# A change to a kernel

A Trainium2 kernel in raw Bass. Each change is traced through the code before it is run; then its result is given, and at the end why.

## The inputs

From the reference program:

~~~python
D_MODEL = 1024
BATCH = 1
SEQ = 512
DEPTH = 2
DEC_BATCH = 8
DEC_SEQ = 16
PAST_LEN = 1024
CHUNK = 64
N_MIXERS = 2
N_ATTN = (DEPTH + 1) // 2
N_GMLP = DEPTH // 2
N_HEADS = 8
HEAD_DIM = D_MODEL // N_HEADS
N_KV_HEADS = 2
ROPE_FRAC_DIV = 4
ROPE_THETA = 500000.0
N_IDX_HEADS = 8
IDX_DIM = 64
TOPK_MAX = 256
Q_BLOCK = 128
O_Q = N_HEADS * HEAD_DIM
O_K = O_Q + N_KV_HEADS * HEAD_DIM
O_V = O_K + N_KV_HEADS * HEAD_DIM
O_QI = O_V + N_IDX_HEADS * IDX_DIM
O_KI = O_QI + IDX_DIM
ATTN_PROJ = O_KI + N_IDX_HEADS
D_GM = D_MODEL
GM_GROUPS = 8
GM_CHUNK = 128
D_FF = 2816
CONV_W = 3
PLE_DIM = 256
EPS = 1e-6
NEG_INF = -1e30
kernel_name = 'hybrid_dsa_gmlp_streaming_step'
_drawn_inputs = setup_inputs
def setup_inputs(seed: int = 0) -> dict:
    key = jax.random.key(seed)
    ks = jax.random.split(key, 32)
    f32 = jnp.float32
    def nrm(k, shape, scale):
        return jax.random.normal(k, shape, f32) * scale
    def gain(k, shape):
        return 1.0 + 0.05 * jax.random.normal(k, shape, f32)
    return {
        'x_prompt': nrm(ks[0], (BATCH, SEQ, D_MODEL), 1.0),
        'x_sample': nrm(ks[1], (DEC_BATCH, DEC_SEQ, D_MODEL), 1.0),
        'cache_k': nrm(ks[2], (N_ATTN, DEC_BATCH, PAST_LEN, N_KV_HEADS, HEAD_DIM), 1.0),
        'cache_v': nrm(ks[3], (N_ATTN, DEC_BATCH, PAST_LEN, N_KV_HEADS, HEAD_DIM), 1.0),
        'cache_kidx': nrm(ks[4], (N_ATTN, DEC_BATCH, PAST_LEN, IDX_DIM), 1.0),
        'state_ffn_conv': nrm(ks[5], (DEPTH, DEC_BATCH, CONV_W - 1, 2 * D_FF), 1.0),
        'p_prompt': nrm(ks[6], (DEPTH, BATCH, SEQ, PLE_DIM), 1.0),
        'p_sample': nrm(ks[7], (DEPTH, DEC_BATCH, DEC_SEQ, PLE_DIM), 1.0),
        'norm_mix': gain(ks[8], (DEPTH, D_MODEL)),
        'attn_w_in': nrm(ks[9], (N_ATTN, D_MODEL, ATTN_PROJ), D_MODEL ** -0.5),
        'attn_q_norm': gain(ks[10], (N_ATTN, HEAD_DIM)),
        'attn_k_norm': gain(ks[11], (N_ATTN, HEAD_DIM)),
        'attn_w_out': nrm(ks[12], (N_ATTN, N_HEADS * HEAD_DIM, D_MODEL), (N_HEADS * HEAD_DIM) ** -0.5),
        'gmlp_w_in': nrm(ks[13], (N_GMLP, D_MODEL, 2 * D_GM), D_MODEL ** -0.5),
        'gmlp_v_norm': gain(ks[14], (N_GMLP, D_GM)),
        'gmlp_w_spatial': nrm(ks[15], (N_GMLP, GM_GROUPS, GM_CHUNK, GM_CHUNK), GM_CHUNK ** -0.5),
        'gmlp_b_spatial': gain(ks[16], (N_GMLP, GM_GROUPS, GM_CHUNK)),
        'gmlp_w_out': nrm(ks[17], (N_GMLP, D_GM, D_MODEL), D_GM ** -0.5),
        'norm_ffn': gain(ks[18], (DEPTH, D_MODEL)),
        'ffn_w_up': nrm(ks[19], (DEPTH, D_MODEL, 2 * D_FF), D_MODEL ** -0.5),
        'ffn_conv_w': nrm(ks[20], (DEPTH, CONV_W, 2 * D_FF), CONV_W ** -0.5),
        'ffn_conv_b': nrm(ks[21], (DEPTH, 2 * D_FF), 0.01),
        'ffn_w_down': nrm(ks[22], (DEPTH, D_FF, D_MODEL), D_FF ** -0.5),
        'norm_ple': gain(ks[23], (DEPTH, D_MODEL)),
        'ple_w_gate': nrm(ks[24], (DEPTH, D_MODEL, D_MODEL), D_MODEL ** -0.5),
        'ple_w_proj': nrm(ks[25], (DEPTH, PLE_DIM, D_MODEL), PLE_DIM ** -0.5),
    }
def setup_inputs(seed=0):
    import zlib
    import numpy as np
    out = dict(_drawn_inputs(seed))
    spreads = {}
    factors = {'attn_q_norm': 6.177, 'ffn_conv_b': 6.374, 'norm_ple': 5.291, 'gmlp_b_spatial': 2.678}
    for name, (base, spread) in spreads.items():
        noise = np.random.default_rng([zlib.crc32(name.encode()), seed]).standard_normal(out[name].shape)
        drawn = base * np.exp(spread * noise) if base else spread * noise
        out[name] = __import__('jax').numpy.asarray(drawn.astype(out[name].dtype))
    for name, factor in factors.items():
        out[name] = (out[name] * factor).astype(out[name].dtype)
    return out
~~~

## The kernel

This version passes the check below. Parts that the changes do not touch are left out, as marked.

~~~python
from contextlib import ExitStack
import concourse.bass as bass
from concourse import mybir
F32, F32R, BF16 = mybir.dt.float32, mybir.dt.float32r, mybir.dt.bfloat16
ACT = mybir.ActivationFunctionType
ALU = mybir.AluOpType
AX = mybir.AxisListType.X
P = 128
D = 1024
KC = D // P
TP, NB, TQ = 512, 8, 16
TS = NB * TQ
T = TP + TS
TT = T // P
PAST = 1024
KEYS = PAST + TQ
H, G, R = 8, 2, 4
# ... lines 18 to 22 left out
PC = 2
WU = 256
CONV_ROOM = 7424
EPS = 1e-6
SCALE = float(P) ** -0.5
NEG = -1e30
TAKEN = -3e38
# ... lines 30 to 38 stand in the diff
def counts(keys):
    return {k: n + 1 for n, k in enumerate(keys)}
def phases():
    out = [("qkv", [KC] * 9), ("attn_out", [KC] * 4)]
    for l in range(2):
        if l:
            out += [("gmlp_v", [KC] * 4), ("gmlp_u", [KC] * 4), ("gmlp_out", [KC] * 4)]
        for q, n in enumerate(PARTS):
# ... lines 47 to 49 left out
PH = phases()
UNITS = [(name, i, k) for name, ks in PH for i, k in enumerate(ks)]
# ... lines 52 to 54 left out
QI, KI, Q, KU, V = (0, 2), 1, 3, 7, 8
ZSTART = [ZQI, ZKI, ZQI + WU, ZQ, ZQ + WU, ZQ + 2 * WU, ZQ + 3 * WU, ZK, ZV]
INDEX_AFTER = 2
WKI = ZEND - ZKI
# ... lines 59 to 64 left out
def bass_hybrid_step(nc, weights, xT_in, pT_in, gains_in, qkgain_in, rope_in, ident_in, onehot_in, qeq_in,
                     keyT_in, val_in, kidxT_in, pastT_in, convw_in, vgain_in, spat_in, spat_s_in, sbias_in,
                     yT_out, k_out, v_out, ki_out, gv_out, conv_out):
    with ExitStack() as ctx:
        def sb(name, shape, dt=F32, stack=ctx):
            return stack.enter_context(nc.sbuf_tensor(name, shape, dt))
        def sem(name):
            return ctx.enter_context(nc.semaphore(name))
        with ExitStack() as ix:
# ... lines 74 to 76 left out
            bias_s = sb("bias_s", [P, KEYS], BF16, ix)
# ... lines 78 to 96 left out
        ident = sb("ident", [P, P])
        ident_b = sb("ident_b", [P, P], BF16)
        ones = sb("ones", [P, P])
        eps = sb("eps", [P, 1])
# ... lines 101 to 105 left out
        warm = sb("warm", [P, 1])
        at = ExitStack()
        qT = sb("qT", [P, H, T], F32, at)
        kT = sb("kT", [P, G, T], F32, at)
        vtok = sb("vtok", [P, TT, G * P], F32, at)
        qiT = sb("qiT", [P, HI // 2, TP], F32, at)
        q_smp = sb("q_smp", [P, NB, H * TQ], F32, at)
        qi_two = sb("qi_two", [P, NB // 2, P], F32, at)
        kiT = sb("kiT", [P, T], F32, at)
# ... lines 115 to 120 stand in the diff
        z = [sb(f"z{i}", [P, TT, WU], F32, pj) for i in range(2)]
        zs = sb("zs", [P, TT, WU], F32, pj)
        z_ki = sb("z_ki", [P, T], F32, pj)
        head_sq = z_ki[:, 0:P]
        rope = sb("rope", [P, TT, 48], F32, pj)
        qkgain = sb("qkgain", [P, 2, P], F32, pj)
        hstat = sb("hstat", [P, 3, TT * 2], F32, pj)
        rope_q = sb("rope_q", [P, 4, TT, 16], F32, pj)
        q_scale = sb("q_scale", [P, 1], F32, pj)
# ... lines 130 to 134 left out
        key_b = [sb(f"key_b{i}", [P, G, KEYS], F32, ad) for i in range(KV)]
        val_b = [sb(f"val_b{i}", [P, 9, G * P], F32, ad) for i in range(KV)]
        bias_p = [bias_p0] + [sb(f"bias_p{j}", [P, (j + 1) * P], BF16, ad) for j in range(1, 4)]
        onehot = sb("onehot", [P, NB * P], BF16, ad)
        probs = [sb(f"probs{i}", [P, KEYS], F32, ad) for i in range(2)]
# ... lines 140 to 154 left out
        a_hi = sb("a_hi", [P, KC, T], F32R)
        a_lo = sb("a_lo", [P, KC, T], F32R)
# ... lines 157 to 186 left out
        psum = ctx.enter_context(nc.psum_tensor("psum", [P, 8, 512], F32))
        flat = psum[:, :, :].rearrange("p b c -> p (b c)")
        NU = len(UNITS)
        FIRST = {name: BASE[name] for name, _ in PH}
# ... lines 191 to 204 left out
        product, n_product = sem("product"), counts([(u, j) for u in range(NU) for j in range(products_of[u])])
# ... lines 206 to 208 left out
        op_hi, n_op_hi = sem("op_hi"), counts(op_keys)
# ... lines 210 to 229 left out
        head_rms, n_head_rms = sem("head_rms"), counts(range(Q, V))
        head_inv, n_head_inv = sem("head_inv"), counts(range(Q, V))
        head_normed, n_head_normed = sem("head_normed"), counts(range(Q, V))
        z_done, n_z_done = sem("z_done"), counts(range(V))
        turned, n_turned = sem("turned"), counts([(i, e) for i in range(V) for e in range(1 if i == KI else 2)])
        turned_out, n_turned_out = sem("turned_out"), counts(list(n_turned))
        s_kout = sem("s_kout")
        s_vout = sem("s_vout")
# ... lines 238 to 253 left out
        w_rows_ready, n_w_rows_ready = sem("w_rows_ready"), counts([0])
        w_rows_turned, n_w_rows_turned = sem("w_rows_turned"), counts([0])
        w_sel_ready, n_w_sel_ready = sem("w_sel_ready"), counts([0])
        sel_done, n_sel_done = sem("sel_done"), counts(range(NB // 2))
# ... lines 258 to 267 stand in the diff
        exp_done, n_exp_done = sem("exp_done"), counts(range(NA))
        sum_inverse, n_sum_inverse = sem("sum_inverse"), counts(range(NA))
        pt_ready, n_pt_ready = sem("pt_ready"), counts(range(NA))
        pt_taken, n_pt_taken = sem("pt_taken"), counts(range(NA))
        out_ready, n_out_ready = sem("out_ready"), counts(range(NA))
        out_taken, n_out_taken = sem("out_taken"), counts(range(NA))
        o_scaled, n_o_scaled = sem("o_scaled"), counts(range(NA))
        o_turned, n_o_turned = sem("o_turned"), counts(range(NA))
        s_key = [sem(f"s_key{i}") for i in range(KV)]
        s_val = [sem(f"s_val{i}") for i in range(KV)]
        key_new, n_key_new = sem("key_new"), counts(range(NB))
# ... lines 279 to 309 left out
        def bank2(j, w):
            return psum[:, 2 * j:2 * j + 2, 0:w]
# ... lines 312 to 315 left out
        def f32(ap):
            return ap.bitcast(F32)
        def padded(ap, n):
# ... lines 319 to 324 stand in the diff
            eng.wait_ge(s_kout, 32)
        def lower_part(eng, u):
            if u in by_pool:
                eng.wait_ge(w_lo_pool, n_w_lo_pool[u])
            else:
                eng.wait_ge(w_lo_ready, n_w_lo_ready[u])
        @block.sync
        def _(sp):
# ... lines 333 to 347 left out
            sp.dma_start(ident[:, :], ident_in).then_inc(s_const, 16)
# ... lines 349 to 356 left out
            def load_kidx(m):
                for r in range(2):
                    rows = slice(DI * r, DI * r + DI)
                    sp.dma_start(kidx_b[m % 2][rows, 0:PAST], kidxT_in[m + 4 * r][rows]).then_inc(s_kidx[m % 2], 16)
# ... lines 361 to 363 left out
                load_unit(u)
            for m in range(2, NB // 2):
                sp.wait_ge(idx_s_ready, n_idx_s_ready[m - 2, 2, 1])
# ... lines 367 to 383 stand in the diff
            for l in range(2):
                if l:
                    sp.wait_ge(pads, n_pads[0, FC - 1])
                    sp.dma_start(pastT[:, :, :], pastT_in[:, 1]).then_inc(s_past, 16)
                first_ple = FIRST[f"ple{l}"]
                for u in range(done, first_ple):
# ... lines 390 to 393 left out
                    name, i, _ = UNITS[u - 1]
# ... lines 395 to 412 left out
        def index_pe(pe, turn):
# ... lines 414 to 451 left out
            for m in range(NB // 2):
                for c, (k0, w) in enumerate(chunks(KEYS)):
                    samples(m, c, k0, w)
                    if m:
                        sel(m - 1, c, k0, w)
                    if c:
# ... lines 458 to 506 stand in the diff
                                            ident[:, :])
                last.then_inc(pt_ready, 1)
            def weigh(s):
                kind, a, h = att[s]
                pe.wait_ge(pt_taken, n_pt_taken[s])
                if s >= 2:
                    pe.wait_ge(out_taken, n_out_taken[s - 2])
                o = psum[:, 6 + s % 2, :]
                if kind == "p":
                    for i in range(a + 1):
                        last = pe.matmul(o[:, 0:P], probsT[s % 2][:, i, :],
                                         vtok[:, i, P * (h // R):P * (h // R) + P], start=(i == 0), stop=(i == a))
                else:
                    pe.wait_ge(s_val[a % KV], 32 * (a // KV + 1))
                    for i in range(9):
                        m = P if i < 8 else TQ
                        for g in range(G):
                            last = pe.matmul(o[64 * g:64 * g + 64, 0:P], probsT[s % 2][0:m, i, 64 * g:64 * g + 64],
                                             val_b[a % KV][0:m, i, P * g:P * g + P], start=(i == 0), stop=(i == 8))
                last.then_inc(out_ready, 1)
            def turn_rows(s):
                pe.wait_ge(o_scaled, n_o_scaled[s])
# ... lines 529 to 542 stand in the diff
                if u - 1 in by_proj:
                    pe.wait_ge(proj_ready, n_proj_ready[int(UNITS[u - 1][0][3]), KC - 2 + j])
                elif u - 1 in by_act:
# ... lines 546 to 576 stand in the diff
                wl = w_lo(u)[:, 0:KC * w].rearrange("p (k c) -> p k c", k=KC)
                if u:
                    lower_part(pe, u)
                for j, tiles in enumerate((range(4), (4,))):
                    free(u, j)
                    if u == INDEX_AFTER + 1 and j:
                        pe.wait_ge(relu_p_ready, len(n_relu_p_ready))
                    if ready and j == 0:
                        for k in range(KC):
# ... lines 586 to 593 left out
                            for t in tiles:
                                out = psum[:, t // 2, WU * (t % 2):WU * (t % 2) + w]
                                for n, (x, ww) in enumerate(((hi, wh), (hi, wl), (lo, wh))):
                                    last = pe.matmul(out, x[:, k, P * t:P * t + P], ww[:, k, :],
                                                     start=(k == 0 and n == 0 and t % 2 == 0),
                                                     stop=(k == KC - 1 and n == 2 and t % 2 == 1),
                                                     skip_group_check=True)
                        last.then_inc(product, 1)
# ... lines 602 to 609 left out
                    last.then_inc(product, 1)
                    extra(u, j)
            def product_ki(u, hi, lo):
                wh = w_hi(u)[:, 0:KC * WKI].rearrange("p (k c) -> p k c", k=KC)
                wl = w_lo(u)[:, 0:KC * WKI].rearrange("p (k c) -> p k c", k=KC)
# ... lines 615 to 621 left out
                last.then_inc(product, 1)
# ... lines 623 to 628 left out
                last.then_inc(product, 1)
                extra(u, 1)
            def product_proj(u, l):
                wh = w_hi(u)[:, 0:PC * D].rearrange("p (k c) -> p k c", k=PC)
                wl = w_lo(u)[:, 0:PC * D].rearrange("p (k c) -> p k c", k=PC)
                lower_part(pe, u)
                pe.wait_ge(p_lo_ready, n_p_lo_ready[l])
                for c in range(KC):
# ... lines 637 to 646 left out
                    last.then_inc(product, 1)
# ... lines 648 to 677 left out
            def extra(u, j):
                name, i, _ = UNITS[u]
# ... lines 680 to 684 left out
                if name == "qkv" and i == KI + 1 and j == 0:
# ... lines 686 to 688 left out
                    pe.transpose(psum[:, 7, 0:P], w_rows[:, :], ident[:, :]).then_inc(w_rows_turned, 1)
# ... lines 690 to 700 left out
            def mix(n):
# ... lines 702 to 707 left out
                for t in range(TT):
                    o = 2048 + 1024 * (n % 2) + P * t
                    last = pe.matmul(flat[:, o:o + P], v_tok[:, t, P * n:P * n + P], spat[n % 2][:, t // 4, :],
                                     start=True, stop=True)
                last.then_inc(mix_ready, 1)
            def operand(stage):
                return lambda k: pe.wait_ge(op_lo, n_op_lo[stage, k])
            for i in range(9):
                if i == KI:
                    product_ki(i, a_hi_0, a_lo_0)
                else:
# ... lines 719 to 727 stand in the diff
                        product_a(FIRST["gmlp_v"] + i, a_hi, a_lo, operand("mix1") if i == 0 else None)
                    for i in range(4):
                        product_b(FIRST["gmlp_u"] + i, a_hi, a_lo, T // 2)
                    for i in range(4):
                        product_b(FIRST["gmlp_out"] + i, g_hi, g_lo, T // 2, operand("gate") if i == 0 else None)
                for q, n in enumerate(PARTS):
                    for i in range(n):
                        product_b(FIRST[f"up{l}{q}"] + i, up_hi[l], up_lo[l], 256,
                                  operand(f"ffn{l}") if q == i == 0 else None)
# ... lines 737 to 767 left out
        def take_scores_act(act):
            act.wait_ge(score_min, n_score_min[0])
            act.activation(score_s[:, :], flat[:, 2048:2048 + KEYS], ACT.Identity, bias=found[:, 0:1]).then_inc(score_taken, 1)
        def attention_act(act, split_hi):
            after_projection(act)
            def turn_out_probs(s):
                kind, a, h = att[s]
                act.wait_ge(pt_ready, n_pt_ready[s])
                if s >= 2:
# ... lines 777 to 783 stand in the diff
                    act.activation(probsT[s % 2][0:TQ, 8, :], flat[0:TQ, 2560:2688], ACT.Copy).then_inc(pt_taken, 1)
            def take_out(s):
                kind, a, h = att[s]
                act.wait_ge(out_ready, n_out_ready[s])
                if kind == "s" and a + KV < NB:
                    b = a + KV
                    act.dma_start(val_b[b % KV][:, 0:8, :], val_in[b]).then_inc(s_val[b % KV], 16)
                    act.dma_start(val_b[b % KV][0:TQ, 8, :], vtok[TQ * b:TQ * b + TQ, TT - 1, :]).then_inc(s_val[b % KV], 16)
                o = psum[:, 6 + s % 2, 0:P]
                act.wait_ge(sum_inverse, n_sum_inverse[s])
                act.activation(o_row[s % 2][:, :], o, ACT.Copy, scale=stat[:, 3, s:s + 1]).then_inc(o_scaled, 1)
            def take_turned(s):
                kind, a, h = att[s]
                act.wait_ge(o_turned, n_o_turned[s])
                o = psum[:, 6 + s % 2, P:2 * P]
                if kind == "p":
                    act.activation(qT[:, h, P * a:P * a + P], o, ACT.Copy).then_inc(out_taken, 1)
                else:
                    act.activation(qT[:, :, TP + TQ * a:TP + TQ * a + TQ], o.rearrange("p (h q) -> p h q", q=TQ), ACT.Copy)\
                       .then_inc(out_taken, 1)
            for s in range(NA + 3):
# ... lines 805 to 817 stand in the diff
                if s >= 3:
                    take_turned(s - 3)
                if 2 <= s < NA + 2:
                    take_out(s - 2)
        def gated_mlp_act(act, split_hi, root_col, root_row, operand_hi, square_x):
            for i in range(4):
# ... lines 824 to 830 left out
                for j, tiles in enumerate((range(4), (4,))):
                    act.wait_ge(product, n_product[u, j])
# ... lines 833 to 845 left out
            act.activation(rcol[:, 6, :], rcol[:, 5, :], ACT.Sqrt, bias=eps[:, 0:1], scale=1.0 / D).then_inc(v_rms, 1)
# ... lines 847 to 860 left out
        def _(act):
# ... lines 862 to 864 left out
            def split_hi(u):
# ... lines 866 to 869 left out
                if u >= 2:
                    act.wait_ge(product, n_product[u - 2, products_of[u - 2] - 1])
                act.activation(w_hi(u)[:, 0:n], w_raw[u % 2][:, 0:n], ACT.Copy).then_inc(w_hi_ready, 1)
            def operand_hi(stage, n, dst, src, gain=None):
                act.activation(dst[:, n, :], src, ACT.Copy, scale=1.0 if gain is None else gains[:, gain, n:n + 1])\
                   .then_inc(op_hi, 1)
# ... lines 876 to 880 left out
            def root_row(norm):
                act.wait_ge(row_sum, n_row_sum[norm])
                act.activation(rms[:, :].rearrange("p (a t) -> p a t", a=2), psum[:, 6:8, 0:T // 2], ACT.Sqrt,
                               bias=eps[:, 0:1], scale=1.0 / D).then_inc(row_rms, 1)
# ... lines 885 to 888 left out
            for n in range(KC):
                act.wait_ge(x_load[n], 16)
                operand_hi("mix0", n, a_hi_0, xT[:, n, :], 0)
                if n == 0:
                    act.wait_ge(s_w0, 16)
                    act.activation(w_hi(0)[:, 0:WU * KC // 2], w_raw[0][:, 0:WU * KC // 2], ACT.Copy).then_inc(w0_hi, 1)
# ... lines 895 to 905 left out
            act.activation(ident_b[:, :], ident[:, :], ACT.Copy).then_inc(s_const, 16)
# ... lines 907 to 915 left out
            def project(i):
# ... lines 917 to 926 left out
                if i == KI:
                    act.wait_ge(product, n_product[i, 0])
                    act.activation(halves(z_ki[0:WKI, :]), psum[0:WKI, 0:2, 0:T // 2], ACT.Copy).then_inc(free_act, 1)
                    act.wait_ge(product, n_product[i, 1])
# ... lines 931 to 937 left out
                for j, tiles in enumerate((range(4), (4,))):
                    act.wait_ge(product, n_product[i, j])
# ... lines 940 to 963 left out
            def turn_out(i, e):
                if (i, e) in n_turned:
                    act.wait_ge(turned, n_turned[i, e])
                    src = flat[:, 2048 + 1024 * e:2048 + 1024 * e + T]
# ... lines 968 to 976 left out
                    elif i in QI:
                        pair = i + e
                        act.activation(qiT[:, pair, :], src[:, 0:TP], ACT.Copy)
                        for half in range(2):
                            a, c = DI * half, DI * half + TQ * pair
                            for r in range(2):
                                last = act.activation(qi_two[DI * r:DI * r + DI, :, c:c + TQ],
                                                      src[a:a + DI, TP + 64 * r:TP + 64 * r + 64]
                                                      .rearrange("p (m q) -> p m q", q=TQ), ACT.Copy)
                    else:
# ... lines 987 to 1001 stand in the diff
                    act.wait_ge(free_dve, n_free_dve[FIRST["attn_out"] + i, n % 2])
                    operand_hi("ffn0", n, g_hi, xT[:, n, :], 1)
                    square_x("ffn0", n)
            for l in range(2):
                if l:
                    gated_mlp_act(act, split_hi, root_col, root_row, operand_hi, square_x)
                for q, np_ in enumerate(PARTS):
                    for i in range(np_):
# ... lines 1010 to 1028 left out
                        if i == 0 and q:
                            act.wait_ge(product, n_product[LAST[f"down{l}{q - 1}"], 1])
                        if i == 0 and not q:
                            act.wait_ge(product, n_product[LAST["gmlp_out" if l else "attn_out"], 1])
                        act.activation(hid_hi[l][:, i, :], hidden[:, :], ACT.Copy).then_inc(h_hi, 1)
                    for i in range(4):
                        split_hi(FIRST[f"down{l}{q}"] + i + 1)
                        if q == len(PARTS) - 1:
# ... lines 1037 to 1039 left out
                            for n in (2 * i, 2 * i + 1):
                                act.wait_ge(free_dve, n_free_dve[FIRST[f"down{l}{q}"] + i, n % 2])
                                square_x(f"ple{l}", n)
                                if n == 0:
                                    act.wait_ge(product, n_product[LAST[f"up{l}{q}"], 1])
                                operand_hi(f"ple{l}", n, up_hi[l], xT[:, n, :], 2 if l == 0 else 5)
                def take_proj(n):
                    act.wait_ge(product, n_product[FIRST[f"ple{l}"], n])
# ... lines 1048 to 1082 left out
        def mask_steps(dve, link):
            last = f32(guess[:, 0:1])
            def count_above():
                dve.tensor_scalar(found_eq[:, :], score_s[:, :], last, None, ALU.is_equal)
                link(dve.tensor_scalar(bias_s[:, :], score_s[:, :], last, 0.0, ALU.is_gt, ALU.add,
                                       accum_out=found[:, 2:3]))
            def rank_equal():
                dve.tensor_tensor_scan(found_rank[:, :], found_eq[:, :], found_eq[:, :], 0.0, ALU.add, ALU.bypass)
                link(dve.tensor_scalar(found[:, 3:4], found[:, 2:3], -1.0, float(TOPK_S), ALU.mult, ALU.add))
            def take_equal():
                link(dve.scalar_tensor_tensor(out=found_eq[:, :], in0=found_rank[:, :], scalar=found[:, 3:4],
                                              in1=found_eq[:, :], op0=ALU.is_le, op1=ALU.mult))
            def hide_samples():
# ... lines 1096 to 1102 stand in the diff
            def inverse_sum(s):
                dve.wait_ge(exp_done, n_exp_done[s])
                dve.reciprocal(stat[:, 3, s:s + 1], stat[:, 2, s:s + 1]).then_inc(sum_inverse, 1)
            def row_max(s):
# ... lines 1107 to 1132 stand in the diff
                    find([3])
# ... lines 1134 to 1142 stand in the diff
            def link(ins):
                links[0] += 1
                ins.then_inc(chain, 1)
                dve.wait_ge(chain, links[0])
            def split_lo(u):
# ... lines 1148 to 1153 left out
            def operand_lo(stage, n, hi, lo, src, gain=None):
                dve.wait_ge(op_hi, n_op_hi[stage, n])
                dve.scalar_tensor_tensor(out=lo[:, n, :], in0=src, scalar=1.0 if gain is None else gains[:, gain, n:n + 1],
                                         in1=f32(hi[:, n, :]), op0=ALU.mult, op1=ALU.subtract).then_inc(op_lo, 1)
            def inverse_col(norm):
                dve.wait_ge(col_sum, n_col_sum[norm])
                dve.tensor_scalar(rcol[:, 0, :], psum[:, 5, 0:TT], 1.0 / D, EPS, ALU.mult, ALU.add).then_inc(col_ms, 1)
# ... lines 1161 to 1177 left out
            for n in range(KC):
# ... lines 1179 to 1182 left out
                if n == 0:
                    dve.wait_ge(w0_hi, 1)
                    dve.tensor_tensor(w_lo(0)[:, 0:WU * KC // 2], w_raw[0][:, 0:WU * KC // 2],
                                      f32(w_hi(0)[:, 0:WU * KC // 2]), ALU.subtract).then_inc(w0_lo, 1)
                if n == 1:
                    dve.wait_ge(w_hi_ready, n_w_hi_ready[0])
                    dve.tensor_tensor(w_lo(0)[:, WU * KC // 2:], w_raw[0][:, WU * KC // 2:],
                                      f32(w_hi(0)[:, WU * KC // 2:]), ALU.subtract).then_inc(w_lo_ready, 1)
# ... lines 1191 to 1209 left out
            def find(tiles):
                for j in tiles:
                    last = dve.max(best[:, j, :], score_p[j][:, :])
                link(last)
            def mark(tiles):
                for j in tiles:
                    last = dve.match_replace(score_p[j][:, :], best[:, j, :], score_p[j][:, :], TAKEN)
                link(last)
            def sum_heads(n):
# ... lines 1219 to 1221 left out
                src, acc, wcol = relu_p[n % 2][:, 0:w], score_p[j][:, :], wi[:, j, h:h + 1]
                if h == 0:
                    ins = dve.tensor_scalar(acc, src, wcol, None, ALU.mult)
                else:
                    dve.wait_ge(summed_heads, n_summed_heads[n - 1])
                    ins = dve.scalar_tensor_tensor(out=acc, in0=src, scalar=wcol, in1=acc, op0=ALU.mult, op1=ALU.add)
# ... lines 1228 to 1231 left out
            count_above, rank_equal, take_equal, hide_samples = mask_steps(dve, link)
            def project(i):
# ... lines 1234 to 1251 left out
                if i == V:
                    link(dve.memset(bias_p[0][:, :], 0.0))
                    dve.memset(bias_p[0][0:64, 64:P], NEG).then_inc(bias_ready, 1)
# ... lines 1255 to 1260 left out
                if Q <= i:
                    zh = zz[:, :, :].rearrange("p t (h d) -> p (t h) d", d=P)
                    dve.wait_ge(head_rms, n_head_rms[i])
                    dve.reciprocal(hstat[:, 2, :], hstat[:, 1, :]).then_inc(head_inv, 1)
# ... lines 1265 to 1270 stand in the diff
                        rotate(zz, 2, P, 16, 0).then_inc(z_done, 1)
                        return
                    if i == Q:
                        dve.wait_ge(rope_q_ready, 4)
# ... lines 1275 to 1290 left out
            def index_dve():
# ... lines 1292 to 1304 left out
                dve.wait_ge(sel_done, len(n_sel_done))
                dve.tensor_reduce(found[:, 0:1], flat[:, 2048:2048 + KEYS], AX, ALU.min, negate=True).then_inc(score_min, 1)
                link(dve.memset(guess[:, 0:1], 1 << 30))
            for i in range(9):
# ... lines 1309 to 1318 stand in the diff
                xn = halves(xT[:, n, :])
                dve.tensor_tensor(xn, bank2(j, T // 2), xn, ALU.add).then_inc(free_dve, 1)
            for i in range(4):
                split_lo(FIRST["attn_out"] + i + 1)
                for j in range(2):
                    add_product(FIRST["attn_out"] + i, j, 2 * i + j)
                for n in (2 * i, 2 * i + 1):
                    operand_lo("ffn0", n, g_hi, g_lo, xT[:, n, :], 1)
            for l in range(2):
                if l:
# ... lines 1329 to 1339 left out
                    for i in range(4):
# ... lines 1341 to 1343 left out
                        for j in range(2):
                            n = 2 * i + j
                            dve.wait_ge(product, n_product[u, j])
# ... lines 1347 to 1370 left out
                for q, np_ in enumerate(PARTS):
                    for i in range(np_):
# ... lines 1373 to 1381 left out
                        for j in range(2):
                            dve.wait_ge(product, n_product[u, j])
# ... lines 1384 to 1417 left out
                for i in range(4):
                    u = FIRST[f"ple{l}"] + 1 + i
                    split_lo(u + 1)
                    for j in range(2):
                        dve.wait_ge(product, n_product[u, j])
# ... lines 1423 to 1453 left out
        def _(pool):
            pool.memset(ones[:, :], 1.0).then_inc(s_const_pool, 1)
            pool.memset(eps[:, :], EPS).then_inc(s_const_pool, 1)
            def add_squares(norm):
                for n in range(KC):
# ... lines 1459 to 1470 left out
                    else:
                        ins = pool.tensor_tensor(square_sum[:, :], square_sum[:, :], square[:, k % 2, :], ALU.add)
# ... lines 1473 to 1488 left out
            pool.dma_start(ki_out[0:TP].rearrange("(t p) c -> p t c", p=P), z[KI % 2][:, 0:4, 0:DI]).then_inc(s_kiout, 16)
            pool.dma_start(ki_out[TP:T], z[KI % 2][:, 4, 0:DI]).then_inc(s_kiout, 16)
            pool.wait_ge(turned_out, n_turned_out[KI, 0])
            pool.wait_ge(pool_zero, n_pool_zero["w_sel"])
            for m in range(NB // 2):
                if m >= 2:
                    pool.wait_ge(idx_s_ready, n_idx_s_ready[m - 2, 2, 1])
                for r in range(2):
                    rows, c = slice(DI * r, DI * r + DI), TP + TQ * (m + 4 * r)
                    ins = pool.tensor_copy(kidx_b[m % 2][rows, PAST:KEYS], kiT[rows, c:c + TQ])
                ins.then_inc(kidx_new, 1)
            pool.wait_ge(z_done, n_z_done[KU])
            pool.dma_start(k_out[0:TP].rearrange("(t p) c -> p t c", p=P), z[KU % 2][:, 0:4, :]).then_inc(s_kout, 16)
            pool.dma_start(k_out[TP:T], z[KU % 2][:, 4, :]).then_inc(s_kout, 16)
            pool.wait_ge(free_act, n_free_act[V, 1])
            pool.dma_start(v_out[0:TP].rearrange("(t p) c -> p t c", p=P), vtok[:, 0:4, :]).then_inc(s_vout, 16)
            pool.dma_start(v_out[TP:T], vtok[:, 4, :]).then_inc(s_vout, 16)
# ... lines 1506 to 1513 stand in the diff
                    gated_mlp_pool(pool)
                    add_squares("ffn1")
                pool.wait_ge(free_dve, n_free_dve[FIRST["gmlp_out" if l else "attn_out"], 0])
# ... lines 1517 to 1542 left out
            pool.wait_ge(s_vout, 32)
            pool.wait_ge(s_kiout, 32)
def kernel(**inputs):
# ... lines 1546 to 1590 left out
    onehot = np.zeros((P, NB, P), np.float32)
# ... lines 1592 to 1644 left out
~~~

## The check

Each version is built for the chip and then run in the instruction-level simulator with its race detector on. The run must end, and the outputs must be finite and agree with the reference within bounds. A version can fail by a data race, a semaphore race, a deadlock, NaN or inf, wrong values, a read of memory that it has not written, or a refusal by the build. The simulator fills memory that was never written with NaN and refuses most reads of bytes that still belong to an earlier tile. The race detector takes semaphore waits and drains, with what follows from them, as order. Queue order serves between TensorE's matmuls and transposes, except in the row-tile case below; on another engine it does not order a compute instruction's write after an earlier compute instruction's read, whatever the distance. It also counts as data races, when nothing orders them, two engines on one PSUM bank and 32-partition quadrant, reads included; two matmuls from different row tiles of one tiling mode into one bank and quadrant; and two Pool instructions in which different Q7 cores both read or both write the same 16 partitions, the cores being counted from each operand's start partition. A wait on an engine's compute instruction covers its earlier compute instructions. Most reads of SBUF or PSUM bytes last written under another tensor's name are refused, padding included.

## Change 1, to the kernel above

~~~diff
--- before.py
+++ after.py
@@ -30,9 +30,10 @@
 TOPK_P, TOPK_S = 128, 256
 KV = 3
 BITS = {3: (7, 2), 4: (4, 2), 5: (4, 2), 6: (4, 2), 7: (4, 0)}
-PAIR_ROUNDS = (2, 2, 3, 2, 2, 3, 2, 0)
-LONG_ROUNDS = (1, 3, 4, 7)
-LONG_ROUNDS_P = (1, 2, 4, 5, 7, 8, 9, 10, 11, 12, 13, 14)
+PAIR_ROUNDS = (1, 1, 2) + (1,) * 12 + (0,)
+LONG_ROUNDS = (4, 8, 12, 15)
+LONG_ROUNDS_P = (1, 2, 4, 5, 7, 8, 9, 10, 12, 13, 14)
+OPENED = ((0, 1), (2, 3), (4,), ())
 ZQ, ZK, ZV, ZQI, ZKI, ZW, ZEND = 0, 1024, 1280, 1536, 2048, 2112, 2120
 PADW = 2 + TP + NB * (2 + TQ) + 16
 CW = TP + NB * (2 + TQ)
@@ -115,6 +116,7 @@
         wi = sb("wi", [P, TT, HI], F32, at)
         pj = ExitStack()
         w_hi_0 = [sb(f"w_hi_0{i}", [P, KC * WU], F32R, pj) for i in range(2)]
+        sb("key_room", [P, 2 * (G * KEYS - KC * WU)], F32, pj)
         w_lo_0 = [sb(f"w_lo_0{i}", [P, KC * WU], F32R, pj) for i in range(2)]
         a_hi_0 = sb("a_hi_0", [P, KC, T], F32R, pj)
         a_lo_0 = sb("a_lo_0", [P, KC, T], F32R, pj)
@@ -258,10 +260,11 @@
         counted, n_counted = sem("counted"), counts(range(30, -1, -1))
         score_min, n_score_min = sem("score_min"), counts([0])
         score_taken, n_score_taken = sem("score_taken"), counts([0])
-        att = [("p", 0, h) for h in range(H)] + [("s", b, 0) for b in range(NB)]
+        att = [item for i in range(NB) for item in (("p", 0, i), ("s", i, 0))]
         att += [("p", j, h) for j in range(1, 4) for h in range(H)]
         NA = len(att)
-        S0, S1 = H, H + NB
+        S1 = 2 * NB
+        smp = [2 * b + 1 for b in range(NB)]
         bias_ready, n_bias_ready = sem("bias_ready"), counts(["p0", "s", "p1", "p2", "p3"])
         logits, n_logits = sem("logits"), counts(range(NA))
         neg_max, n_neg_max = sem("neg_max"), counts(range(NA))
@@ -319,6 +322,18 @@
             return ap[:, TP:TP + n * (TQ + 2)].rearrange("p (i e) -> p i e", e=TQ + 2)[:, :, 0:2]
         def chunks(width, size=512):
             return [(c, min(size, width - c)) for c in range(0, width, size)]
+        def key_of(b):
+            return (b + 1) % KV
+        def score_bank(s):
+            if s < S1:
+                return psum[:, 2, P:2 * P]
+            return psum[:, (s - S1) % 3, 0:P * (att[s][1] + 1)]
+        def turned_bank(s):
+            if s < S1:
+                return psum[:, 5, P:2 * P]
+            return psum[:, 3 + (s - S1) % 3, 0:P * (att[s][1] + 1)]
+        def last_user(s):
+            return s - 1 if s < S1 else max(s - 3, S1 - 1)
         def after_projection(eng):
             eng.wait_ge(free_act, n_free_act[LAST["qkv"], 1])
             eng.wait_ge(turned_out, len(n_turned_out))
@@ -367,17 +382,20 @@
                 load_kidx(m)
             for u in range(INDEX_AFTER + 4, FIRST["attn_out"] + 2):
                 load_unit(u)
+            sp.wait_ge(product, n_product[KU, 1])
+            sp.dma_start(key_b[key_of(0)][:, :, 0:PAST], keyT_in[0]).then_inc(s_key[key_of(0)], 16)
             after_projection(sp)
             for b in range(NB):
                 if b >= KV:
-                    sp.wait_ge(logits, n_logits[S0 + b - KV])
-                sp.dma_start(key_b[b % KV][:, :, 0:PAST], keyT_in[b]).then_inc(s_key[b % KV], 16)
+                    sp.wait_ge(logits, n_logits[smp[b - KV]])
                 if b == 0:
                     sp.dma_start(onehot[:, :], onehot_in).then_inc(s_onehot, 16)
+                else:
+                    sp.dma_start(key_b[key_of(b)][:, :, 0:PAST], keyT_in[b]).then_inc(s_key[key_of(b)], 16)
                 if b < KV:
                     sp.dma_start(val_b[b][:, 0:8, :], val_in[b]).then_inc(s_val[b], 16)
                     sp.dma_start(val_b[b][0:TQ, 8, :], vtok[TQ * b:TQ * b + TQ, TT - 1, :]).then_inc(s_val[b], 16)
-            sp.wait_ge(logits, n_logits[S1 - 1])
+            sp.wait_ge(logits, n_logits[smp[NB - 1]])
             for n0 in (0, KC // 2):
                 sp.dma_start(xT[:, n0:n0 + KC // 2, :], xT_in[:, n0:n0 + KC // 2, :]).then_inc(s_xr, 16)
             done = FIRST["attn_out"] + 2
@@ -458,49 +476,52 @@
                         head_pair(PAIRS_AHEAD + 2 * m + c - 1)
             for c, (k0, w) in enumerate(chunks(KEYS)):
                 sel(NB // 2 - 1, c, k0, w)
-        def attention_pe(pe):
+        def attention_pe(pe, open_output):
             pe.wait_ge(free_act, n_free_act[LAST["qkv"], 1])
             pe.wait_ge(turned_out, len(n_turned_out))
             def scores(s):
                 kind, a, h = att[s]
                 if kind == "p":
-                    if S1 <= s < S1 + 3:
-                        pe.wait_ge(exp_done, n_exp_done[S1 - 1])
-                    elif s >= 3:
-                        pe.wait_ge(exp_done, n_exp_done[s - 3])
+                    if s:
+                        pe.wait_ge(exp_done, n_exp_done[last_user(s)])
                     if h == 0:
                         pe.wait_ge(bias_ready, n_bias_ready[f"p{a}"])
-                    w = P * (a + 1)
-                    pe.matmul(psum[:, s % 3, 0:w], ident_b[:, :], bias_p[a][:, :], start=True, stop=False)
-                    pe.matmul(psum[:, s % 3, 0:w], qT[:, h, P * a:P * a + P], kT[:, h // R, 0:w],
+                    out = score_bank(s)
+                    pe.matmul(out, ident_b[:, :], bias_p[a][:, :], start=True, stop=False)
+                    pe.matmul(out, qT[:, h, P * a:P * a + P], kT[:, h // R, 0:P * (a + 1)],
                               start=False, stop=True).then_inc(logits, 1)
                     return
-                pe.wait_ge(exp_done, n_exp_done[s - 1])
-                if a == 0:
+                if a:
+                    pe.wait_ge(exp_done, n_exp_done[s - 2])
+                else:
                     pe.wait_ge(bias_ready, n_bias_ready["s"])
                     pe.wait_ge(s_onehot, 16)
-                pe.wait_ge(s_key[a % KV], 16 * (a // KV + 1))
+                pe.wait_ge(s_key[key_of(a)], 16 * (a // KV + 1))
                 pe.wait_ge(key_new, n_key_new[a])
-                for c, (k0, w) in enumerate(chunks(KEYS)):
+                for c, (k0, w) in enumerate(chunks(PAST)):
                     pe.matmul(psum[:, c, 0:w], onehot[:, P * a:P * a + P], bias_s[:, k0:k0 + w],
                               start=True, stop=False, skip_group_check=True)
+                for c, (k0, w) in enumerate(chunks(KEYS)):
+                    if k0 == PAST:
+                        pe.wait_ge(exp_done, n_exp_done[s - 1])
+                        for g in range(G):
+                            pe.matmul(psum[64 * g:64 * g + 64, c, 0:w], onehot[:, P * a + 64 * g:P * a + 64 * g + 64],
+                                      bias_s[:, k0:k0 + w], start=True, stop=False, skip_group_check=True)
                     for g in range(G):
                         last = pe.matmul(psum[64 * g:64 * g + 64, c, 0:w],
                                          q_smp[:, a, 64 * g:64 * g + 64],
-                                         key_b[a % KV][:, g, k0:k0 + w], start=False, stop=True, skip_group_check=True)
+                                         key_b[key_of(a)][:, g, k0:k0 + w], start=False, stop=True, skip_group_check=True)
                 last.then_inc(logits, 1)
             def turn_probs(s):
                 kind, a, h = att[s]
                 pe.wait_ge(exp_done, n_exp_done[s])
                 if kind == "p":
-                    if S1 <= s < S1 + 3:
-                        pe.wait_ge(pt_taken, n_pt_taken[S1 - 1])
-                    elif s >= 3:
-                        pe.wait_ge(pt_taken, n_pt_taken[s - 3])
+                    if s:
+                        pe.wait_ge(pt_taken, n_pt_taken[last_user(s)])
                     for i in range(a + 1):
-                        last = pe.transpose(psum[:, 3 + s % 3, P * i:P * i + P], probs[s % 2][:, P * i:P * i + P], ident[:, :])
+                        last = pe.transpose(turned_bank(s)[:, P * i:P * i + P], probs[s % 2][:, P * i:P * i + P], ident[:, :])
                 else:
-                    pe.wait_ge(pt_taken, n_pt_taken[s - 1])
+                    pe.wait_ge(pt_taken, n_pt_taken[last_user(s)])
                     for i in range(9):
                         m = P if i < 8 else TQ
                         last = pe.transpose(flat[0:m, 1536 + P * i:1536 + P * i + P], probs[s % 2][:, P * i:P * i + m],
@@ -529,14 +550,18 @@
                 pe.transpose(psum[:, 6 + s % 2, P:2 * P], o_row[s % 2][:, :], ident[:, :]).then_inc(o_turned, 1)
             scores(0)
             for s in range(NA + 3):
+                if s < S1 and att[s][0] == "s" and s >= 2:
+                    weigh(s - 2)
                 if 1 <= s <= NA:
                     turn_probs(s - 1)
-                if 2 <= s < NA + 2:
-                    weigh(s - 2)
                 if s >= 3:
                     turn_rows(s - 3)
+                if 2 <= s < NA + 2 and not (s < S1 and att[s][0] == "s"):
+                    weigh(s - 2)
                 if s + 1 < NA:
                     scores(s + 1)
+                if s >= NA - 1:
+                    open_output(OPENED[s - NA + 1])
         @block.tensor
         def _(pe):
             def free(u, j):
@@ -546,31 +571,39 @@
                     pe.wait_ge(free_act, n_free_act[u - 1, j])
                 elif u >= 1:
                     pe.wait_ge(free_dve, n_free_dve[u - 1, j])
-            def product_b(u, hi, lo, split, ready=None):
+            def part_b(u, hi, lo, split, j, ks, ready=None):
                 K = UNITS[u][2]
                 wh = w_hi(u)[:, 0:K * WU].rearrange("p (k c) -> p k c", k=K)
                 wl = w_lo(u)[:, 0:K * WU].rearrange("p (k c) -> p k c", k=K)
+                for k in ks:
+                    if ready and j == 0:
+                        ready(k)
+                    for n, (w, x) in enumerate(((wh, hi), (wh, lo), (wl, hi))):
+                        for bank, t0, t1 in ((0, 0, split), (1, split, T)):
+                            last = pe.matmul(psum[:, 2 * j + bank, 0:t1 - t0], w[:, k, P * j:P * j + P],
+                                             x[:, k, t0:t1], start=(k == 0 and n == 0),
+                                             stop=(k == K - 1 and n == 2))
+                return last
+            def product_b(u, hi, lo, split, ready=None, opened=0):
+                K = UNITS[u][2]
                 lower_part(pe, u)
-                def part(j, ks):
-                    for k in ks:
-                        if ready and j == 0:
-                            ready(k)
-                        for n, (w, x) in enumerate(((wh, hi), (wh, lo), (wl, hi))):
-                            for bank, t0, t1 in ((0, 0, split), (1, split, T)):
-                                last = pe.matmul(psum[:, 2 * j + bank, 0:t1 - t0], w[:, k, P * j:P * j + P],
-                                                 x[:, k, t0:t1], start=(k == 0 and n == 0),
-                                                 stop=(k == K - 1 and n == 2))
-                    return last
                 kept = {"down": 1, "gmlp": 2}.get(UNITS[u][0][:4], 0) if ready else 0
                 if kept:
                     for j in range(2):
                         free(u, j)
-                        part(j, range(K - kept))
+                        part_b(u, hi, lo, split, j, range(K - kept), ready)
                 for j in range(2):
                     if not kept:
                         free(u, j)
-                    part(j, range(K - kept, K) if kept else range(K)).then_inc(product, 1)
+                    ks = range(K - kept, K) if kept else range(opened if j == 0 else 0, K)
+                    part_b(u, hi, lo, split, j, ks, ready).then_inc(product, 1)
                     extra(u, j)
+            def open_output(ks):
+                u = FIRST["attn_out"]
+                lower_part(pe, u)
+                free(u, 0)
+                if ks:
+                    part_b(u, a_hi, a_lo, T // 2, 0, ks, operand("attn"))
             def product_a(u, hi, lo, ready=None):
                 w = WIDTH[u]
                 wh = w_hi(u)[:, 0:KC * w].rearrange("p (k c) -> p k c", k=KC)
@@ -719,9 +752,10 @@
                     product_a(i, a_hi_0, a_lo_0, operand("mix0") if i == 0 else None)
                 if i == INDEX_AFTER:
                     index_pe(pe, turn)
-            attention_pe(pe)
+            attention_pe(pe, open_output)
             for i in range(4):
-                product_b(FIRST["attn_out"] + i, a_hi, a_lo, T // 2, operand("attn") if i == 0 else None)
+                product_b(FIRST["attn_out"] + i, a_hi, a_lo, T // 2, operand("attn") if i == 0 else None,
+                          opened=sum(map(len, OPENED)) if i == 0 else 0)
             for l in range(2):
                 if l:
                     for i in range(4):
@@ -777,7 +811,7 @@
                     act.wait_ge(out_ready, n_out_ready[s - 2])
                 if kind == "p":
                     w = a + 1
-                    src = psum[:, 3 + s % 3, 0:P * w].rearrange("p (i r) -> p i r", r=P)
+                    src = turned_bank(s).rearrange("p (i r) -> p i r", r=P)
                     act.activation(probsT[s % 2][:, 0:w, :], src, ACT.Copy).then_inc(pt_taken, 1)
                 else:
                     act.activation(probsT[s % 2][:, 0:8, :], flat[:, 1536:2560].rearrange("p (i r) -> p i r", r=P), ACT.Copy)
@@ -805,13 +839,13 @@
                 if s < NA:
                     kind, a, h = att[s]
                     w = P * (a + 1) if kind == "p" else KEYS
-                    src = psum[:, s % 3, 0:w] if kind == "p" else flat[:, 0:w]
+                    src = score_bank(s) if kind == "p" else flat[:, 0:w]
                     act.wait_ge(neg_max, n_neg_max[s])
                     if s >= 2:
                         act.wait_ge(pt_ready, n_pt_ready[s - 2])
                     act.activation(probs[s % 2][:, 0:w], src, ACT.Exp, bias=stat[:, 1, s:s + 1],
                                    accum_out=stat[:, 2, s:s + 1]).then_inc(exp_done, 1)
-                if s == NA - 3:
+                if s == S1 - 3:
                     split_hi(FIRST["attn_out"])
                 if 1 <= s <= NA:
                     turn_out_probs(s - 1)
@@ -987,15 +1021,12 @@
                         last = act.activation(kiT[:, :], src, ACT.Copy)
                     last.then_inc(turned_out, 1)
             for i in range(9):
+                if i == V:
+                    act.activation(warm[:, :], eps[:, :], ACT.Exp)
                 project(i)
                 if i == INDEX_AFTER:
                     index_act(act, turn_out, lambda: take_scores_act(act))
-            act.activation(warm[:, :], eps[:, :], ACT.Exp)
             attention_act(act, split_hi)
-            act.wait_ge(out_taken, len(n_out_taken))
-            act.wait_ge(s_vout, 32)
-            for n in range(KC):
-                operand_hi("attn", n, a_hi, qT[:, n, :])
             for i in range(4):
                 split_hi(FIRST["attn_out"] + i + 1)
                 for n in (2 * i, 2 * i + 1):
@@ -1096,7 +1127,7 @@
                 link(dve.tensor_tensor(found_eq[:, :], found_eq[:, :], bias_s[:, :], ALU.add))
                 dve.tensor_scalar(bias_s[:, :], found_eq[:, :], 0.5, NEG, ALU.is_lt, ALU.mult).then_inc(bias_ready, 1)
             return count_above, rank_equal, take_equal, hide_samples
-        def attention_dve(dve, link, split_lo, find, mark, hide_samples):
+        def attention_dve(dve, link, split_lo, operand_lo, find, mark, hide_samples):
             def hide(j):
                 link(dve.tensor_scalar(bias_p[j][:, :], score_p[j][:, :], TAKEN / 2, NEG, ALU.is_gt, ALU.mult))
                 dve.memset(bias_p[j][0:64, P * j + 64:P * j + P], NEG).then_inc(bias_ready, 1)
@@ -1107,26 +1138,27 @@
                 if s:
                     inverse_sum(s - 1)
                 kind, a, h = att[s]
-                src = psum[:, s % 3, 0:P * (a + 1)] if kind == "p" else flat[:, 0:KEYS]
+                src = score_bank(s) if kind == "p" else flat[:, 0:KEYS]
                 dve.wait_ge(logits, n_logits[s])
                 dve.tensor_reduce(stat[:, 1, s:s + 1], src, AX, ALU.max, negate=True).then_inc(neg_max, 1)
-            row_max(0)
-            row_max(1)
+            def operand_attn(h):
+                dve.wait_ge(out_taken, n_out_taken[NA - H + h])
+                dve.tensor_copy(a_hi[:, h, :], qT[:, h, :]).then_inc(op_hi, 1)
+                operand_lo("attn", h, a_hi, a_lo, qT[:, h, :])
             hide_samples()
-            for s in range(2, S0):
+            for s in range(S1):
                 row_max(s)
-            after_projection(dve)
-            for b in range(NB):
-                row_max(S0 + b)
-                for _ in range(PAIR_ROUNDS[b]):
+                for _ in range(PAIR_ROUNDS[s]):
                     find([1, 2])
                     mark([1, 2])
-                if b == NB - 2:
+                if s == S1 - 2:
+                    after_projection(dve)
                     hide(1)
                     hide(2)
-                if b in LONG_ROUNDS:
+                if s in LONG_ROUNDS:
                     find([3])
                     mark([3])
+            dve.wait_ge(s_vout, 32)
             for s in range(S1, NA):
                 row_max(s)
                 if s - S1 in LONG_ROUNDS_P:
@@ -1134,9 +1166,12 @@
                     mark([3])
                 if s == S1 + 2 * H - 1:
                     hide(3)
-                if s == NA - 3:
                     split_lo(FIRST["attn_out"])
+                if s >= NA - 4:
+                    operand_attn(s - NA + 4)
             inverse_sum(NA - 1)
+            for h in range(4, H):
+                operand_attn(h)
         @block.vector
         def _(dve):
             links = [0]
@@ -1265,6 +1300,8 @@
                     search(dve, link, range(left - 1, left - 1 - late, -1))
                     if i == KU:
                         count_above()
+                        find([3])
+                        mark([3])
                     dve.wait_ge(head_normed, n_head_normed[i])
                     if i == KU:
                         link(dve.tensor_tensor(zh, zh, qkgain[:, 1, :].unsqueeze(1).broadcast_to([P, 2 * TT, P]), ALU.mult))
@@ -1309,10 +1346,7 @@
                 project(i)
                 if i == INDEX_AFTER:
                     index_dve()
-            attention_dve(dve, link, split_lo, find, mark, hide_samples)
-            dve.wait_ge(s_vout, 32)
-            for n in range(KC):
-                operand_lo("attn", n, a_hi, a_lo, qT[:, n, :])
+            attention_dve(dve, link, split_lo, operand_lo, find, mark, hide_samples)
             dve.wait_ge(s_xr, 32)
             def add_product(u, j, n):
                 dve.wait_ge(product, n_product[u, j])
@@ -1506,8 +1540,8 @@
             after_projection(pool)
             for b in range(NB):
                 if b >= KV:
-                    pool.wait_ge(logits, n_logits[S0 + b - KV])
-                pool.tensor_copy(key_b[b % KV][:, :, PAST:KEYS], kT[:, :, TP + TQ * b:TP + TQ * b + TQ]).then_inc(key_new, 1)
+                    pool.wait_ge(logits, n_logits[smp[b - KV]])
+                pool.tensor_copy(key_b[key_of(b)][:, :, PAST:KEYS], kT[:, :, TP + TQ * b:TP + TQ * b + TQ]).then_inc(key_new, 1)
             add_squares("ffn0")
             for l in range(2):
                 if l:
~~~

### Trace

1. Inventory, in diff order.
 - Constants: `PAIR_ROUNDS`, `LONG_ROUNDS`, `LONG_ROUNDS_P` and the new `OPENED`.
 - SBUF: `key_room`, 64 floats, between `w_hi_0` and `w_lo_0`.
 - `att` now alternates prompt tile 0 and samples; `smp` and `S1` change.
 - Helpers: `key_of`, `score_bank`, `turned_bank`, `last_user`.
 - SP: an early DMA into `key_b[1]`; rotated slots.
 - PE: `scores`, `turn_probs`, loop order, `part_b`, `open_output`.
 - ACT: bank names, `split_hi` at `S1 - 3`, the `warm` Exp moved, the attn `operand_hi` loop removed with its waits on `out_taken` and `s_vout`.
 - DVE: new order, `operand_attn`, one round for tile 3 in KU.
 - Pool: `key_of` and `smp`.

2. Round counts. `TOPK_P` is 128 at 8 per `max`, so 16 rounds. Tiles 1 and 2: 1+1+2+12 = 16 by s=14, where `hide(1)` and `hide(2)` run. Tile 3: 1 in KU, 4 in `LONG_ROUNDS`, 11 in `LONG_ROUNDS_P` = 16. The last is at s-S1=14, before `hide(3)` at 15. `PAIR_ROUNDS` has 16 entries for s=0..15. Counts agree.

3. Does the early DMA into `key_b[1]` land on live bytes? A key buffer is 2*1040 = 2080 floats, a `w_hi_0` buffer 2048. Measured from the start of `w_hi_0`, with `key_b` starting there, slot 1 is [2080, 4160). `w_hi_0[1]` plus `key_room` end at 4096+64 = 4160, just before `w_lo_0[0]`. Unit 7 is the last user of `w_hi_0[1]`; V is unit 8 and uses the other. SP waits `n_product[KU, 1]`, and that product followed `lower_part(pe, 7)`, so the splitting reads are finished too. The lines between the two stacks are left out, but the size of `key_room` fits exactly this layout.

4. Key slots. b=0,3,6 use slot 1; b=1,4,7 slot 2; b=2,5 slot 0. PE waits `16 * (a // KV + 1)`: 16, 32, 48 for slot 1. Refill b=3 waits `logits[smp[0]]` = item 1. Pool's copy for b=3 waits the same. The DMA fills 0:PAST and Pool fills PAST:KEYS, both under the name `key_b`, and PE waits for both. Closed.

5. Score banks in the mixed phase. Prompt uses bank 2 columns 128:256; samples use banks 0, 1 and bank 2 columns 0:16. Item 0 starts after V's `free_act`. Item 1 writes banks 0 and 1 at once, and waits `exp_done[0]` before bank 2. Item 2 waits `exp_done[1]`. Item 3 waits `exp_done[1]` for banks 0 and 1, then `exp_done[2]` for bank 2. Item 15 waits 13, then 14. Each `exp_done` follows `neg_max`, so DVE's read is covered as well. ACT and DVE never read the same bank at once, because the next logits for that bank need the earlier exp.

6. Could `start=True` in bank 2 wipe an open sum? The Trainium skill's PSUM page says a first matmul clears the bits of the whole bank in the quadrants written. Prompt groups close before another begins. The sample's bank 2 has starts on partitions 0:64 and 64:128, different quadrants, both before the key matmuls. The onehot slice `P*a+64*g` gives the same rows as the full-width form. Sums stay right.

7. Later prompts: s=16,17,18 use banks 0,1,2 after `exp_done[15]`; s=19 waits `exp_done[16]`. Turned banks: sample 3,4,5 columns 0:128, prompt bank 5 columns 128:256, each waiting `pt_taken[s-1]`; from s=16 banks 3..5 rotate with the same rule. `probs` waits `pt_ready[s-2]`, `probsT` waits `out_ready[s-2]`. No overlap.

8. Deadlock in the PE order? At s=3, `weigh(1)` comes first: it needs `pt_taken[1]` from ACT trip 2, whose `pt_ready[1]` came on PE trip 2. At s=4, `turn_rows(1)` precedes `weigh(2)`: `o_scaled[1]` needs `out_ready[1]`, given on trip 3, and `sum_inverse[1]` from `row_max(2)`. At s=15, `weigh(13)` needs `out_taken[11]`, ACT trip 14, whose `o_turned[11]` is PE trip 14. No cycle.

9. Opening the output product: NA=40. At s=39 PE runs k=0,1 into banks 0 and 1. Items 37, 38, 39 held banks 0, 1, 2. `turn_probs(38)` waited `exp_done[38]`, which covers item 37, so both banks are free. k=2,3 at s=40, k=4 at s=41, nothing at 42; then `range(5, 8)` continues with no second start. j=1 uses banks 2 and 3 after `exp_done[39]` and `pt_taken[39]`.

10. Operands: DVE at s=36..39 waits `out_taken[32..35]`. The first comes from ACT trip 35, needing only `row_max` up to 35 and `sum_inverse[33]`. `op_lo` 0,1 serve PE at 39. Index 4 waits `out_taken[36]`, ACT trip 39, after `inverse_sum(39)`; PE wants it at 41, after `turn_rows(36)` at 39. Head h is complete once its item 32+h is copied, as all other tiles came earlier on ACT. No cycle, no stale columns.

11. `op_hi` now has two incrementing engines. mix0 by ACT finished before the projections. ACT's next, ffn0, waits `free_dve` of attn_out, which needs every attn `op_lo`, hence every attn `op_hi`. The increments are ordered. DVE's `tensor_copy` of fp32 into the F32R buffer is a legal SBUF copy, and `operand_lo` subtracts what was actually written.

12. Does `a_hi` touch bytes still in use at s=36? Both buffers together are 10240 floats; the keys and values before `bias_p` and `probs` occupy 6240+6912 = 13152. From a common base only dead sample buffers are hit, and `out_taken[32]` covers their PE reads. Lines 140 to 154 are left out. The address of `w_hi(9)`, now written at s=13 while sample values live, is also left out; printed lines show no clash.

13. Removed waits: ACT lost `s_vout`, but DVE waits it before s=16 and ACT's `square_x` and ffn0 operand follow `free_dve`. Only `split_hi(10)` goes earlier, with its own product wait. The Exp `warm` before V costs no Sqrt, since `head_rms` excludes V.

14. DVE's earlier `find([3])` reads `score_p[3]` after linked search steps, which wait out earlier DVE writes; `find` and `mark` each link. `best` is now written before `after_projection`; its allocation is left out. `bias_ready` keeps its order p0, s, p1, p2, p3, and `bias_p[1]` is written only after `after_projection` at s=14.

15. Forecast: nothing printed leads to a failure. The riskiest new access is the write of `key_b[1]` during projection, closed by `sp.wait_ge(product, n_product[KU, 1])` with `key_room`. What remains is hidden placement of `w_hi`, `best` and `a_hi`, where a data race would show.

Verdict before the run: it passes the check (chance of passing: 80 in 100).

### Result

The version passed the check. It also gave the right result on a Trainium2 chip.

## Why change 1 passed

A near version failed with a data race:

~~~text
PsumBankConflict: PSUM bank conflict (core 0): PE WRITE(psum) and the earlier Activation READ(psum) both use PSUM bank 2, partitions 0-31, and nothing orders them: the earlier instruction is Activation instruction #259 and engine PE is only synchronized with Activation instructions through #258.
Prior Instruction I-12378 : ACT Activation wait:S[neg_max]>=1 out=[dt.float32@probs0_set:[[1040, 128], [1, 128]], dt.float32@stat_set+80:[[160, 128], [1, 1]]] in=[dt.float32@psum_set+1152:[[4096, 128], [1, 128]], dt.float32@stat_set+40:[[160, 128], [1, 1]], 1, 0] func=ActivationFunctionType.Exp  update:S[exp_done]++1
[cut]
~~~

From that version to this one (the hunks that bear on the fault; one other is left out):

~~~diff
--- before.py
+++ after.py
@@ -325,20 +325,14 @@
         def key_of(b):
             return (b + 1) % KV
-        def beside(s):
-            return s <= S1 and att[s][0] == "p"
-        def last_user(s):
-            if beside(s):
-                return s - 2 if s == S1 else s - 4
-            return max(s - 3, S1 if (s - S1) % 3 == 2 else S1 - 1)
         def score_bank(s):
-            if beside(s):
-                o = P + P * (s // 2 % 2) if s < S1 else P
-                return psum[:, 2, o:o + P * (att[s][1] + 1)]
+            if s < S1:
+                return psum[:, 2, P:2 * P]
             return psum[:, (s - S1) % 3, 0:P * (att[s][1] + 1)]
         def turned_bank(s):
-            if beside(s):
-                o = P + P * (s // 2 % 2) if s < S1 else P
-                return psum[:, 5, o:o + P * (att[s][1] + 1)]
+            if s < S1:
+                return psum[:, 5, P:2 * P]
             return psum[:, 3 + (s - S1) % 3, 0:P * (att[s][1] + 1)]
+        def last_user(s):
+            return s - 1 if s < S1 else max(s - 3, S1 - 1)
         def after_projection(eng):
             eng.wait_ge(free_act, n_free_act[LAST["qkv"], 1])
@@ -489,5 +483,5 @@
                 kind, a, h = att[s]
                 if kind == "p":
-                    if s >= 4:
+                    if s:
                         pe.wait_ge(exp_done, n_exp_done[last_user(s)])
                     if h == 0:
@@ -505,8 +499,13 @@
                 pe.wait_ge(s_key[key_of(a)], 16 * (a // KV + 1))
                 pe.wait_ge(key_new, n_key_new[a])
-                for c, (k0, w) in enumerate(chunks(KEYS)):
+                for c, (k0, w) in enumerate(chunks(PAST)):
                     pe.matmul(psum[:, c, 0:w], onehot[:, P * a:P * a + P], bias_s[:, k0:k0 + w],
                               start=True, stop=False, skip_group_check=True)
                 for c, (k0, w) in enumerate(chunks(KEYS)):
+                    if k0 == PAST:
+                        pe.wait_ge(exp_done, n_exp_done[s - 1])
+                        for g in range(G):
+                            pe.matmul(psum[64 * g:64 * g + 64, c, 0:w], onehot[:, P * a + 64 * g:P * a + 64 * g + 64],
+                                      bias_s[:, k0:k0 + w], start=True, stop=False, skip_group_check=True)
                     for g in range(G):
                         last = pe.matmul(psum[64 * g:64 * g + 64, c, 0:w],
@@ -518,11 +517,10 @@
                 pe.wait_ge(exp_done, n_exp_done[s])
                 if kind == "p":
-                    if s >= 4:
+                    if s:
                         pe.wait_ge(pt_taken, n_pt_taken[last_user(s)])
                     for i in range(a + 1):
                         last = pe.transpose(turned_bank(s)[:, P * i:P * i + P], probs[s % 2][:, P * i:P * i + P], ident[:, :])
                 else:
-                    if a:
-                        pe.wait_ge(pt_taken, n_pt_taken[s - 2])
+                    pe.wait_ge(pt_taken, n_pt_taken[last_user(s)])
                     for i in range(9):
                         m = P if i < 8 else TQ
~~~

The easiest place to break is PSUM bank 2, which prompt and sample items now share. A prompt item uses `psum[:, 2, P:2 * P]`. A sample's last 16 keys use columns 0:16 of the same bank, and disjoint columns do not help, because the check and the Trainium skill's PSUM page work by bank and 32-partition quadrant.

The passing code writes only `chunks(PAST)`, banks 0 and 1, before the previous exp ends. At `k0 == PAST` it runs `pe.wait_ge(exp_done, n_exp_done[s - 1])` and only then starts bank 2. Prompt items after item 0 wait on `last_user(s)`, which is `s - 1` while `s < S1`.

The near version issued all one-hot matmuls over `chunks(KEYS)` without that wait. Its message names an ACT Exp reading psum offset 1152 = 2*512 + 128, with bias at stat offset 40, which is item 0. The PE write carries no id in the printed part; it is likely item 1's one-hot matmul into bank 2. There PE was ordered with Activation only through #258, while the Exp is #259. In that version prompt items waited only from `s >= 4`, and on an older item. The turned banks had the same shape; that fault is not run.

The trace in hindsight. Step 5 decided it: it traced bank 2 across the alternating items, which is where the near version raced.

Three details are false.
- Step 5, "Item 1 writes banks 0 and 1 at once": with `a` = 0 it first waits for `bias_ready`, `s_onehot`, `s_key` and `key_new`; only an exp wait is absent.
- Step 7, "each waiting pt_taken[s-1]": item 0 skips it through `if s:`.
- Step 10, "sum_inverse[33]": the last `sum_inverse` that ACT itself waits for before `out_taken[32]` is `sum_inverse[32]`, since `take_turned(32)` precedes `take_out(33)` on ACT.

Steps 3, 12 and 14 rested on left-out placement of the stacks, `w_hi`, `best` and `a_hi`. The pass shows that the check finds no fault there; the chip's right result is separate evidence.

To carry over. When two kinds of work are interleaved so that they share a PSUM bank, check every first write to that bank for a wait on the other kind's last reader, whatever columns each uses.
